# A change to a kernel

A Trainium2 kernel in raw Bass. Each change is traced through the code before it is run; then its result is given, and at the end why.

## The inputs

From the reference program:

~~~python
D_MODEL = 1024
BATCH = 1
SEQ = 256
DEPTH = 2
RMS_EPS = 1e-5
SSD_EXPAND = 2
SSD_INNER = SSD_EXPAND * D_MODEL
SSD_HEAD_DIM = 64
SSD_HEADS = SSD_INNER // SSD_HEAD_DIM
SSD_STATE = 128
SSD_GROUPS = 4
SSD_HPG = SSD_HEADS // SSD_GROUPS
SSD_CONV = 4
SSD_CHUNK = 128
SSD_CONV_CH = SSD_INNER + 2 * SSD_GROUPS * SSD_STATE
ATTN_HEAD_DIM = 128
ATTN_KV_HEADS = D_MODEL // ATTN_HEAD_DIM
ATTN_PATTERNS = ((128, 1), (512, 4), (2048, 16))
ATTN_N_PAT = len(ATTN_PATTERNS)
ATTN_Q_HEADS = ATTN_N_PAT * ATTN_KV_HEADS
ATTN_OUT = ATTN_KV_HEADS * ATTN_HEAD_DIM
ATTN_BLOCK = 128
ROPE_THETA = 500000.0
ROPE_DIM = ATTN_HEAD_DIM // 4
FFN_HIDDEN = -(-8 * D_MODEL // (3 * 256)) * 256
_SEGMENTS = (SSD_INNER, SSD_CONV_CH, SSD_HEADS, ATTN_Q_HEADS * ATTN_HEAD_DIM,
             ATTN_OUT, ATTN_OUT, D_MODEL, D_MODEL)
IN_SPLITS = tuple(int(s) for s in np.cumsum(_SEGMENTS)[:-1])
N_IN = int(sum(_SEGMENTS))
PLE_DIM = 256
MIX_WIDTH = D_MODEL
RET_HEAD_DIM = 128
def setup_inputs(seed=0):
    out = dict(first_inputs(seed))
    for name, value in second_inputs(seed + 1).items():
        if name != "x":
            out[name + "_2"] = value
    return out
def setup_inputs(seed=0):
    import zlib
    import numpy as np
    out = dict(_drawn_inputs(seed))
    spreads = {}
    factors = {'d_skip': 4.931,
     'ssd_norm': 2.779,
     'ret_norm_g_2': 5.82,
     'q_norm_g_2': 8.0,
     'k_norm_g_2': 8.0,
     'ple_norm_g_2': 4.488,
     'rel_bias_2': 6.977}
    for name, (base, spread) in spreads.items():
        noise = np.random.default_rng([zlib.crc32(name.encode()), seed]).standard_normal(out[name].shape)
        drawn = base * np.exp(spread * noise) if base else spread * noise
        out[name] = __import__('jax').numpy.asarray(drawn.astype(out[name].dtype))
    for name, factor in factors.items():
        out[name] = (out[name] * factor).astype(out[name].dtype)
    return out
~~~

## The kernel

This version passes the check below. Parts that the changes do not touch are left out, as marked.

~~~python
from contextlib import ExitStack
import numpy as np
import concourse.bass as bass
from concourse import mybir
F32 = mybir.dt.float32
F32R = mybir.dt.float32r
U16 = mybir.dt.uint16
ALU = mybir.AluOpType
ACT = mybir.ActivationFunctionType
AX = mybir.AxisListType
P = 128
D = 1024
KD = D // P
S = 256
T = S // P
L = 2
INNER, GROUPS, STATE = 2048, 4, 128
HEADS = 32
HPG = HEADS // GROUPS
HD = INNER // HEADS
TAPS = 4
FFN = 2816
KF = FFN // P
EPS1, EPS2 = 1e-5, 1e-6
NEG = -1e30
SCALE = float(P) ** -0.5
PATTERNS = ((128, 1), (512, 4), (2048, 16))
NPAT = len(PATTERNS)
BUCKETS, MAX_DIST = 32, 2048
REV = S + P
RING = 3
CH = 2048
W_COLS = 512
# ... lines 34 to 37 left out
DT_AT = 5120
NT1 = len(TILES1)
SSD_AT = 2 * NT1
ATT_AT = SSD_AT + INNER // 256
OUT_AT = ATT_AT + D // 256
GU_AT = OUT_AT + D // 256
NGU = FFN // 256
DOWN_AT = GU_AT + 2 * NGU
SINGLES = 4
DOWN_FULL = (KF - SINGLES) // 2
# ... lines 48 to 50 left out
FULL_AT = DOWN_AT + SINGLES
PAIRED1 = (OUT_AT - 1, GU_AT - 1, CHUNKS1 - 1)
QUARTERS = ((0, 0), (1, 0), (0, 1), (1, 1))
ACT_TILE = [sum(name[0] not in "xBC" for name in TILES1[:i + 1]) for i in range(NT1)]
VEC_TILE = [sum(name[0] in "xBC" for name in TILES1[:i + 1]) for i in range(NT1)]
# ... lines 56 to 58 left out
PLE_AT = 12
OUT2_AT = 2 * NT2 + 1
GATE_AT = OUT2_AT + D // 256
# ... lines 62 to 64 left out
C_MIX, C_FFN, C_CW, C_CB, C_SN = 0, 8, 16, 112, 136
C_DTB, C_AL, C_DS, C_WDT = 152, 184, 216, 248
N_PAR1 = C_WDT + KD * HEADS
C_NG, C_YW, C_QN, C_KN, C_FG, C_PT = 0, 8, 16, 17, 18, 26
N_PAR2 = C_PT + 2 * S
N_PAR = max(N_PAR1, N_PAR2)
K_ID, K_GAIN, K_TRI, K_LATER, K_STEPS, K_MASK = 0, 136, 144, 272, 400, 528
K_ROPE1 = K_MASK + NPAT * S
K_KDEC = K_ROPE1 + 2 * T * 32
K_HEAD = K_KDEC + 4
N_CONST1 = K_HEAD + HEADS
K_ROPE2 = 0
K_DECAY = K_ROPE2 + 2 * T * P
K_QPOW = K_DECAY + 4 * P
N_CONST2 = K_QPOW + 4 * P
VCH1, SCH1 = 70, 4
def tile_chunk(i):
    return 2 * i + (2 * i >= PLE_AT)
class Chain:
    def __init__(self, sem):
        self.sem, self.base, self.n = sem, 0, 0
    def start(self, base):
        self.base, self.n = base, 0
    def then(self, eng, ins):
        ins.then_inc(self.sem, 1)
        self.n += 1
        eng.wait_ge(self.sem, self.base + self.n)
class Signal:
    def __init__(self, sem, per):
        self.sem, self.per = sem, per
    def at(self, layer, n):
        return layer * self.per + n
def bc(ap, *shape):
    return ap.to_broadcast([P, *shape])
def build(nc, stream, pars, const1, const2, onehot, relb, final_g, ple_g, w_x, out, rev):
    ctx = ExitStack()
    with ctx:
        def sb(name, shape, dt=F32):
            return ctx.enter_context(nc.sbuf_tensor(name, shape, dt))
        def sem(name):
            return ctx.enter_context(nc.semaphore(name))
        W = sb("w_raw", [P, RING, CH])
        WH = sb("w_high", [P, RING, CH], F32R)
        WL = sb("w_low", [P, RING, CH], F32R)
# ... lines 109 to 125 left out
        X = sb("scratch", [P, 16384])
        ps = ctx.enter_context(nc.psum_tensor("ps", [P, 8, 512], F32))
# ... lines 128 to 136 left out
        at = [0]
        def cut(n, start=None):
            if start is None:
                start, at[0] = at[0], at[0] + n
            return X[:, start:start + n]
        def early(name, part, tile, n, dt=F32):
            at_byte = b_at + (part * 24 + tile) * S * 4
            return nc.alloc_sbuf_tensor_at(name, [P, n], dt, offset=at_byte)
# ... lines 145 to 148 left out
        EM = [early(f"ssd_decay{i}", 1, 16 + 4 * i, HPG * P)[:, :].rearrange("p (e l) -> p e l", e=HPG)
              for i in range(2)]
        DR = [early(f"decay_rows{t}", 1, 8 + 4 * t, HPG * P, F32R) for t in range(T)]
        def words(name, at_col, shape):
            return nc.alloc_sbuf_tensor_at(name, [P, *shape], U16, offset=x_at + at_col * 4)
        BC0 = cut(2048)
        BC = BC0.rearrange("p (j s) -> p j s", j=8)
        gate_s = BC0.rearrange("p (t n) -> p t n", t=T)
        Y0 = cut(2048)
        Y = [Y0[:, i * 1024:(i + 1) * 1024].rearrange("p (t n) -> p t n", t=T) for i in range(2)]
        gate_a = Y0.rearrange("p (t n) -> p t n", t=T)
        BTOK_AT = at[0]
# ... lines 161 to 164 left out
        Q_AT = at[0]
# ... lines 166 to 169 left out
        ac_words = [Q0[:, 1024 + i * 512:1536 + i * 512].bitcast(U16).rearrange("p (n h) -> p n h", h=2) for i in range(2)]
        act_half = [words(f"act_halves{i}", i * 512, [1024]) for i in range(2)]
        act_turn = [words(f"act_turned_halves{i}", 1024 + i * 512, [8, P]) for i in range(2)]
        actT = Q0[:, 2048:3072].rearrange("p (i n) -> p i n", i=2)
        actT_words = [Q0[:, 2048 + i * 512:2560 + i * 512].bitcast(U16).rearrange("p (n h) -> p n h", h=2) for i in range(2)]
        E_AT = at[0]
# ... lines 176 to 203 left out
        at[0] = 0
# ... lines 205 to 220 left out
        MV_AT = at[0]
# ... lines 222 to 225 left out
        ST_AT = at[0]
        sT = cut(1024).rearrange("p (t h n) -> p t h n", t=T, h=4)
        V2 = cut(2048)
        ev2 = [V2[:, i * 1024:(i + 1) * 1024].rearrange("p (t n) -> p t n", t=T) for i in range(2)]
# ... lines 230 to 233 left out
        ret_half = [words(f"ret_halves{n}", (ST_AT, MV_AT)[n], [2 * T * 512])[:, :] for n in range(2)]
# ... lines 235 to 247 left out
        def tiny(n):
            sat[0] += n
            return small[:, sat[0] - n:sat[0]]
# ... lines 251 to 285 left out
        def signal(name, per):
            return Signal(sem(name), per)
# ... lines 288 to 290 left out
        step_ps = signal("step_ps", 5)
        bc_ps = signal("bc_ps", 2)
        xt_ps = signal("xt_ps", GROUPS)
        row_ps = signal("row_ps", 2 * GROUPS)
        state_ps = signal("state_ps", GROUPS)
        yd_ps = signal("yd_ps", 2 * GROUPS)
        off_ps = signal("off_ps", GROUPS)
        yt_ps = signal("yt_ps", 2 * GROUPS)
        qk_ps = signal("qk_ps", 1)
        qk_split = signal("qk_split", 7)
        qk_turned = [signal("qk_turned0", 16 * 4), signal("qk_turned1", 16 * 3)]
        score_ps = signal("score_ps", 8)
        pt_ps = signal("pt_ps", 8)
        o_ps = signal("o_ps", 8)
        act_split = signal("act_split", NGU)
        act_turned = signal("act_turned", 16 * NGU)
        t0_done = signal("t0_done", 1)
        att_done = signal("att_done", 3)
        out_done = signal("out_done", 3)
        down_done = signal("down_done", 3)
        tile_out = signal("tile_out", ACT_TILE[-1])
        start_high = signal("start_high", 4)
        merged_high = signal("merged_high", 4)
        ffn_high = signal("ffn_high", 4)
        start_squared = signal("start_squared", 1)
        ffn_squared = signal("ffn_squared", 1)
        start_root = signal("start_root", 1)
        ffn_root = signal("ffn_root", 1)
        rinv_out = signal("rinv_out", 1)
        conv_first = signal("conv_first", 6)
        conv_act = signal("conv_act", 6)
# ... lines 322 to 336 left out
        act_whole = signal("act_whole", NGU)
# ... lines 338 to 369 left out
        act_rows = signal("act_rows", NGU)
# ... lines 371 to 375 left out
        ret_split = signal("ret_split", 2)
# ... lines 377 to 401 left out
        rotated = signal("rotated", 2)
# ... lines 403 to 428 left out
        XT = (2, 5, 8, 11)
        ZT = (6, 9, 12, 14)
        QK = (("k0", 3, 1, 15), ("q0", 7, 1, 21), ("q2", 10, 1, 27), ("q4", 13, 1, 33),
              ("k1", 17, 1, 44), ("q1", 19, 0, 46), ("q3", 20, 2, 46), ("q5", 21, 1, 47))
        QK_SPLIT = (12, 20, 26, 32, 42, 44, 46)
        QK_MERGE = (14, 24, 30, 34, 46, 47, 48)
        QK_LAST = 47
        CONV_AT = 4
        HEAD_AT = (36, 38, 40, 42, 48, 50, 52, 54)
        assert [TILES1.index(q[0]) for q in QK] == [q[1] for q in QK]
        assert all(TILES1[i] == f"x{g}" for g, i in enumerate(XT)) and all(TILES1[i] == f"z{g}" for g, i in enumerate(ZT))
        RET_SPLIT, RET_MERGE = (6, 8), (9, 11)
        def tok(t):
            return slice(t * P, (t + 1) * P)
        def four(ap):
            return ap.rearrange("p (j n) -> p j n", j=4)
        def words_of(ap):
            return ap.rearrange("p t n -> p (t n)").bitcast(U16).rearrange("p (n h) -> p n h", h=2)
        def half_of(i):
            return slice(i * 512, (i + 1) * 512)
        def part_of(w, c, i):
            return w[:, c, i * CH // 2:(i + 1) * CH // 2]
        @block.sync
        def _(sp):
            def load_h(q):
                t, i = QUARTERS[q]
                sp.dma_start(h[:, t, half_of(i)], w_x[t * P:(t + 1) * P, half_of(i)]).then_inc(h_loaded[q], 16)
            def load_rows(l, g, t):
                if g == 0:
                    sp.wait_ge(rows_masked.sem, rows_masked.at(l, 1))
                    sp.wait_ge(cumt_out.sem, cumt_out.at(l, 1))
                else:
                    sp.wait_ge(row_ps.sem, row_ps.at(l, 2 * (g - 1) + t + 1))
                n = t * 2 * HEADS + g * 2 * HPG
                sp.dma_start(DR[t][0:2, :].bitcast(F32), cumT[n:n + 2 * HPG, :].bitcast(F32)).then_inc(rows_loaded[t].sem, 16)
            def turn_qk(l, c):
                for n, at_c in enumerate(QK_SPLIT):
                    if c == at_c + 3:
                        sp.wait_ge(qk_split.sem, qk_split.at(l, n + 1))
                        sp.dma_start_transpose(qk_turn[n].rearrange("p (m r) -> p m r", r=P), qk_half[n])\
                            .then_inc(qk_turned[n % 2].sem, 16)
            def load(idx, slot, block, off, n):
                sp.wait_ge(split_done, idx + 1)
                sp.dma_start(W[:, slot, 0:n], stream[bass.ds(block * P, P), off:off + n]).then_inc(w_loaded[slot], 16)
            def load_half(c, i, loaded):
                sp.dma_start(part_of(W, c, i), stream[c * P:(c + 1) * P, i * CH // 2:(i + 1) * CH // 2]).then_inc(loaded, 16)
            load_h(0)
            load_h(1)
# ... lines 477 to 481 left out
            load_half(1, 1, w_loaded[1])
            sp.dma_start(par[:, :], pars[0:P, :]).then_inc(par_loaded, 16)
            for l in range(L):
                for c in range(1, 70):
# ... lines 486 to 488 left out
                    if l == 0 and c == 2:
                        sp.dma_start(con[:, K_TRI:N_CONST1], const1[:, K_TRI:N_CONST1]).then_inc(masks_loaded, 16)
                    for g, i in enumerate(XT):
                        for t in range(T):
                            if c == (13 if g == 0 else 2 * i + 6 + 2 * t):
                                load_rows(l, g, t)
                sp.wait_ge(ffn_weighted.sem, ffn_weighted.at(l, 4))
                sp.dma_start(par[:, :], pars[bass.ds((l + 1) * P, P), :]).then_inc(par_loaded, 16)
                for c in range(70, CHUNKS1 + 1):
                    k = c - DOWN_AT
                    if c < DOWN_AT:
                        load(l * CHUNKS1 + c, c % RING, l * BLOCKS1 + c, 0, CH)
                    elif c < FULL_AT:
                        load(l * CHUNKS1 + c, c % RING, l * BLOCKS1 + DOWN_AT + k // 2, k % 2 * D, D)
                    else:
                        load(l * CHUNKS1 + c, c % RING, l * BLOCKS1 + c - SINGLES // 2, 0, CH)
                    for j in range(NGU):
                        if c == GU_AT + 2 * j + 8:
                            sp.wait_ge(act_split.sem, act_split.at(l, j + 1))
                            sp.dma_start_transpose(act_turn[j % 2][:, :, :], act_half[j % 2][:, :]).then_inc(act_turned.sem, 16)
            sp.wait_ge(merged_rows.sem, merged_rows.at(L - 1, 4))
            sp.dma_start(M0, final_g).then_inc(final_loaded, 16)
            sp.dma_start(c2, const2).then_inc(tables_loaded, 16)
            sp.dma_start(rev_in[:, 0:REV], onehot).then_inc(rev_loaded, 16)
            sp.dma_start(rev_in[:, REV:REV + 4], relb).then_inc(rev_loaded, 16)
            for l in range(L):
                for c in range(l == 0, CHUNKS2):
                    k = l * CHUNKS2 + c
                    load(BASE2 + k, k % RING, L * BLOCKS1 + k, 0, CH)
                    for n in range(2):
                        if c == RET_SPLIT[n] + 3:
                            sp.wait_ge(ret_split.sem, ret_split.at(l, n + 1))
                            sp.dma_start_transpose(ret_back[n].rearrange("p (m r) -> p m r", r=P), ret_half[n])\
                                .then_inc(ret_turned[n].sem, 16)
                    if l + 1 < L and c == GATE_AT + 2:
                        sp.wait_ge(ret_weighted.sem, ret_weighted.at(l, T))
                        sp.dma_start(par[:, :], pars[bass.ds((l + L + 1) * P, P), :]).then_inc(par_loaded, 16)
            for q, (t, i) in enumerate(QUARTERS):
                sp.wait_ge(out_ready, q + 1)
                sp.dma_start(out[t * P:(t + 1) * P, half_of(i)], h[:, t, half_of(i)]).then_inc(stored, 16)
            sp.wait_ge(par_loaded, 2 * L * 16)
            sp.wait_ge(stored, 4 * 16)
        @block.tensor
        def _(pe):
            def products(o, hi, lo, whi, wlo, start, stop, **kw):
                nc.tensor.matmul(o, hi, whi, start=start, stop=False, **kw)
                nc.tensor.matmul(o, hi, wlo, start=False, stop=False, **kw)
                return nc.tensor.matmul(o, lo, whi, start=False, stop=stop, **kw)
            def turn(o, i):
                return nc.tensor.transpose(o, i, ident)
            pe.wait_ge(late_loaded, 16)
            def start_turn(l, q):
                t, i = QUARTERS[q]
                if l:
                    pe.wait_ge(start_h.sem, start_h.at(l - 1, q + 1))
                else:
                    pe.wait_ge(h_loaded[q], 16)
                if q >= 2:
                    pe.wait_ge(start_weighted.sem, start_weighted.at(l, q - 1))
                for j in range(4):
                    last = turn(ps[:, 4 + q % 2, tok(j)], h[:, t, tok(4 * i + j)])
                last.then_inc(start_cols.sem, 1)
            def merged_turn(l, q):
                t, i = QUARTERS[q]
                pe.wait_ge(merged_rows.sem, merged_rows.at(l, q + 1))
                for j in range(4):
                    last = turn(ps[:, 4 + q, tok(j)], rows[:, t, tok(4 * i + j)])
                last.then_inc(merged_cols.sem, 1)
            def ffn_turn(l, q):
                t, i = QUARTERS[q]
                pe.wait_ge(ffn_h.sem, ffn_h.at(l, q + 1))
                pe.wait_ge(merged_ready.sem, merged_ready.at(l, q + 1))
                for j in range(4):
                    last = turn(ps[:, 4 + q, tok(j)], h[:, t, tok(4 * i + j)])
                last.then_inc(ffn_cols.sem, 1)
# ... lines 564 to 737 left out
            def tiles_of(c):
                if c < ATT_AT:
                    return 2 * (c - SSD_AT), 2 * (c - SSD_AT) + 1
                if c < OUT_AT:
                    return 16 + 2 * (c - ATT_AT), 17 + 2 * (c - ATT_AT)
                if c < GU_AT:
                    return 2 * (c - OUT_AT), 2 * (c - OUT_AT) + 1
                if c < FULL_AT:
                    return (c - DOWN_AT,)
                return SINGLES + 2 * (c - FULL_AT), SINGLES + 2 * (c - FULL_AT) + 1
            def chunk(l, c):
# ... lines 749 to 796 left out
                    def wait_for(t, ks):
                        if ks[0] == 0:
                            pe.wait_ge(tile_out.sem, tile_out.at(l, ACT_TILE[-1] - 1 + t))
                        pe.wait_ge(y_ready.sem, y_ready.at(l, 2 * (ks[0] // 4) + t + 1))
                    by_rows(parts, (0, 1, 2, 3), bH, bL, 0, 15, wait_for, t0_done=t0_done)
                elif c < OUT_AT:
                    def wait_for(t, ks):
                        if ks[0] == 16:
                            pe.wait_ge(ssd_gated.sem, ssd_gated.at(l, t + 1))
                        pe.wait_ge(o_ready.sem, o_ready.at(l, ks[1] - 15))
# ... lines 807 to 811 left out
                    def wait_for(t, ks):
                        pe.wait_ge(merged_ready.sem, merged_ready.at(l, 2 * (ks[0] // 4) + t + 1))
# ... lines 814 to 818 left out
                elif c < DOWN_AT:
                    j, half = (c - GU_AT) // 2, (c - GU_AT) % 2
                    b = 2 * (j % 2)
                    if j >= 2 and half == 0:
                        pe.wait_ge(act_rows.sem, act_rows.at(l, j - 1))
                    for t in range(T):
                        if c in (GU_AT, GU_AT + 1):
# ... lines 826 to 833 left out
                else:
                    def wait_for(t, ks):
                        if c == DOWN_AT and t == 1:
                            pe.wait_ge(act_rows.sem, act_rows.at(l, NGU - 1))
                        pe.wait_ge(act_ready.sem, act_ready.at(l, ks[-1] // 2 + 1))
                    if c in PAIRED1:
# ... lines 840 to 850 left out
            def heads_to_cols(o, src):
                for hh in range(4):
                    for t in range(T):
                        last = turn(ps[:, o + hh // 2, (hh % 2) * S + t * P:(hh % 2) * S + (t + 1) * P], src[:, t, tok(hh)])
                return last
            def ret_turn(l):
                pe.wait_ge(mpt_out.sem, mpt_out.at(l, 1))
                for t in range(T):
                    pe.wait_ge(merged_rows.sem, merged_rows.at(L + l, t + 1))
                    for j in range(4):
                        last = turn(ps[:, 4 + t, tok(j)], rows2[:, t, tok(j)])
                    last.then_inc(merged_cols.sem, 1)
            def mem_turn(l):
                for t in range(T):
                    pe.wait_ge(merged_rows.sem, merged_rows.at(L + l, T + t + 1))
                    for j in range(4):
                        last = turn(ps[:, 4 + t, tok(j)], rows2[:, t, tok(4 + j)])
                    last.then_inc(merged_cols.sem, 1)
            def gate_turn(l, q):
                t, i = QUARTERS[q]
                pe.wait_ge(ffn_h.sem, ffn_h.at(L + l, q + 1))
                for j in range(4):
                    last = turn(ps[:, 4 + q, tok(j)], h[:, t, tok(4 * i + j)])
                last.then_inc(ffn_cols.sem, 1)
            def before2(l, c):
# ... lines 876 to 899 left out
                if c == 11:
                    pe.wait_ge(normed.sem, normed.at(l, 1))
                    pe.wait_ge(kv_out.sem, kv_out.at(l, 1))
                    heads_to_cols(4, ev2[1]).then_inc(mo_t_ps.sem, 1)
                if c == 12:
                    pe.wait_ge(normed.sem, normed.at(l, 2))
                    pe.wait_ge(s_decayed.sem, s_decayed.at(l, 1))
                    heads_to_cols(6, ev2[0]).then_inc(mo_t_ps.sem, 1)
                if c == 13:
                    pe.wait_ge(mo_t_out.sem, mo_t_out.at(l, 1))
# ... lines 910 to 980 left out
                    def wait_for(t, ks):
                        if ks[0] == 0:
                            pe.wait_ge(tile2_out.sem, tile2_out.at(l, NT2 - 1 + t))
                        if ks[0] < 4:
                            pe.wait_ge(merged_ready.sem, merged_ready.at(L + l, t + 1))
                        else:
                            pe.wait_ge(merged_ready.sem, merged_ready.at(L + l, T + t + 1))
# ... lines 988 to 993 left out
                    def wait_for(t, ks):
                        pe.wait_ge(ffn_ready.sem, ffn_ready.at(L + l, 2 * (ks[0] // 4) + t + 1))
# ... lines 996 to 1006 left out
        def _(act):
            chain = scalar_chain
            def done(l, c, base=0):
                act.wait_ge(products_done, l * CHUNKS1 + c + 1 + RING)
            def split_high(l, c):
                n = D if DOWN_AT <= c < FULL_AT else CH
                act.wait_ge(w_loaded[c % RING], (l * (CHUNKS1 // RING) + c // RING + 1) * 16)
                act.wait_ge(products_done, l * CHUNKS1 + c + 1)
                nc.scalar.activation(WH[:, c % RING, 0:n], W[:, c % RING, 0:n], ACT.Copy).then_inc(high_ready, 1)
            def squared(q):
                t, i = QUARTERS[q]
                return nc.scalar.activation(rows[:, t, half_of(i)], h[:, t, half_of(i)], ACT.Square,
                                            accum_out=squares4[:, q:q + 1])
            def high(q, src):
                t, i = QUARTERS[q]
                return nc.scalar.activation(uH[:, 4 * i:4 * i + 4, tok(t)], four(src), ACT.Copy)
            def start_to_high(l, q):
                act.wait_ge(start_weighted.sem, start_weighted.at(l, q + 1))
                high(q, colsF[:, q, :]).then_inc(start_high.sem, 1)
            def ffn_to_high(l, q):
                act.wait_ge(ffn_weighted.sem, ffn_weighted.at(l, q + 1))
                high(q, colsF[:, q, :]).then_inc(ffn_high.sem, 1)
            act.dma_start(con[:, 0:K_TRI], const1[:, 0:K_TRI]).then_inc(late_loaded, 16)
            act.wait_ge(set_up, 1)
            for l in range(L):
# ... lines 1032 to 1042 left out
                else:
                    start_to_high(l, 0)
                    start_to_high(l, 1)
                    act.wait_ge(half_loaded[0], 16)
                    nc.scalar.activation(part_of(WH, 0, 0), part_of(W, 0, 0), ACT.Copy).then_inc(half_high, 1)
                    act.wait_ge(w_loaded[0], 16)
                    nc.scalar.activation(part_of(WH, 0, 1), part_of(W, 0, 1), ACT.Copy).then_inc(high_ready, 1)
                    squared(0)
                    squared(1)
                    start_to_high(l, 2)
                    act.wait_ge(half_loaded[1], 16)
                    nc.scalar.activation(part_of(WH, 1, 0), part_of(W, 1, 0), ACT.Copy).then_inc(half_high, 1)
                start_to_high(l, 3)
                if l == 0:
                    act.wait_ge(w_loaded[1], 16)
                    nc.scalar.activation(part_of(WH, 1, 1), part_of(W, 1, 1), ACT.Copy).then_inc(high_ready, 1)
                if l:
                    act.wait_ge(start_h.sem, start_h.at(l - 1, 4))
# ... lines 1061 to 1066 left out
                act.wait_ge(step_ps.sem, step_ps.at(l, 1))
                nc.scalar.activation(dtT[0:2 * HEADS, :], ps[0:2 * HEADS, 4, 0:S], ACT.Copy).then_inc(dtt_out.sem, 1)
                act.wait_ge(step_ps.sem, step_ps.at(l, 2))
                nc.scalar.activation(rinv_rows, ps[:, 5, 0:S], ACT.Copy).then_inc(rinv_out.sem, 1)
                for c in range(4, CHUNKS1):
                    split_high(l, c)
# ... lines 1073 to 1136 left out
                    if c == 10:
                        act.wait_ge(step_ps.sem, step_ps.at(l, 5))
                        nc.scalar.activation(cumT[:, :], ps[:, 5, 0:P], ACT.Copy).then_inc(cumt_out.sem, 1)
                    if c == 10:
                        act.wait_ge(bc_ps.sem, bc_ps.at(l, 1))
                        nc.scalar.activation(btok, four(ps[:, 4, :]), ACT.Copy).then_inc(btok_out.sem, 1)
                    for n in range(7):
                        if c == QK_MERGE[n]:
# ... lines 1145 to 1158 left out
                    for g, i in enumerate(XT):
                        if c == 2 * i + 8:
                            act.wait_ge(state_ps.sem, state_ps.at(l, g + 1))
                            if g:
                                act.wait_ge(off_ps.sem, off_ps.at(l, g))
                            nc.scalar.activation(state, ps[:, 6, :], ACT.Copy).then_inc(state_out.sem, 1)
                        for t, at_c in ((0, 2 * i + 7), (1, 2 * i + 9)):
                            if c == at_c:
# ... lines 1167 to 1194 left out
                    for n, s in enumerate(HEAD_AT):
                        if c == s + 4:
                            act.wait_ge(pt_ps.sem, pt_ps.at(l, n + 1))
                            if n:
                                act.wait_ge(o_ps.sem, o_ps.at(l, n))
                            nc.scalar.activation(pT, ps[:, 7, 0:S + P], ACT.Copy).then_inc(pt_out.sem, 1)
                        if c == s + 5:
                            act.wait_ge(o_ps.sem, o_ps.at(l, n + 1))
                            nc.scalar.activation(bH[:, 16 + n, :], ps[:, 6, 0:S], ACT.Copy).then_inc(o_high.sem, 1)
                    if c in (OUT_AT, OUT_AT + 1):
                        for q in ((0, 1, 2) if c == OUT_AT else (3,)):
# ... lines 1206 to 1214 left out
                    if c == GU_AT + 1:
                        ffn_to_high(l, 3)
                    if c == GU_AT + 2:
                        act.wait_ge(ffn_h.sem, ffn_h.at(l, 4))
                        squared(2)
                        squared(3).then_inc(ffn_squared.sem, 1)
                    if c == GU_AT + 3:
                        act.wait_ge(ffn_sum.sem, ffn_sum.at(l, 1))
                        nc.scalar.activation(ssum, ssum, ACT.Sqrt, bias=eps1, scale=1.0 / D).then_inc(ffn_root.sem, 1)
                    for j in range(NGU):
                        if c == GU_AT + 2 * j + 4:
                            done(l, GU_AT + 2 * j + 1)
                            if j >= 2:
                                act.wait_ge(act_rows.sem, act_rows.at(l, j - 1))
                            if j == 0:
                                act.wait_ge(ffn_rinv.sem, ffn_rinv.at(l, 1))
                            b = 2 * (j % 2)
                            for t in range(T):
                                ins = nc.scalar.activation(sg[:, j % 2, t, :], ps[:, b + t, 0:256], ACT.Silu, scale=rinv_ff[:, t:t + 1])
                            ins.then_inc(gate_act.sem, 1)
                        if c == GU_AT + 2 * j + 5:
                            act.wait_ge(act_rows.sem, act_rows.at(l, j + 1))
                            nc.scalar.activation(act_half[j % 2][:, :].rearrange("p (h n) -> p h n", h=2),
                                                 ac_words[j % 2].rearrange("p n h -> p h n"), ACT.Copy).then_inc(act_split.sem, 1)
                        if c == GU_AT + 2 * j + 7:
                            act.wait_ge(act_turned.sem, act_turned.at(l, 16 * (j + 1)))
                            if j >= 2:
                                act.wait_ge(act_ready.sem, act_ready.at(l, j - 1))
                            nc.scalar.activation(actT_words[j % 2].rearrange("p n h -> p h n"),
                                                 act_turn[j % 2][:, :, :].rearrange("p (h m) n -> p h (m n)", h=2), ACT.Copy)\
                                .then_inc(act_whole.sem, 1)
                        if c == GU_AT + 2 * j + 8:
                            act.wait_ge(act_whole.sem, act_whole.at(l, j + 1))
                            nc.scalar.activation(bH[:, 2 * j:2 * j + 2, :], actT[:, j % 2, :].rearrange("p (i s) -> p i s", i=2),
                                                 ACT.Copy).then_inc(act_high.sem, 1)
                assert chain.n == SCH1, chain.n
            chain.start(L * SCH1)
            def split2_high(l, c):
                n = l * CHUNKS2 + c
                act.wait_ge(w_loaded[n % RING], ((BASE2 + n) // RING + 1) * 16)
                act.wait_ge(products_done, BASE2 + n + 1)
                nc.scalar.activation(WH[:, n % RING, :], W[:, n % RING, :], ACT.Copy).then_inc(high_ready, 1)
            def done2(l, c):
                act.wait_ge(products_done, l * CHUNKS2 + (BASE2 + c + 1 + RING))
            def squared_quarter(q):
                t, i = QUARTERS[q]
                return nc.scalar.activation(dump[q], h[:, t, half_of(i)], ACT.Square, accum_out=squares4[:, q:q + 1])
            def start2_to_high(l, q):
                act.wait_ge(start_weighted.sem, start_weighted.at(L + l, q + 1))
                high(q, cols2[:, q, :]).then_inc(start_high.sem, 1)
            def start2_squared(l, q):
                act.wait_ge(start_h.sem, start_h.at(L + l - 1, q + 1))
                squared_quarter(q).then_inc(squared2.sem, 1)
            def gate_to_high(l, q):
                act.wait_ge(ffn_cols.sem, ffn_cols.at(L + l, q + 1))
                high(q, ps[:, 4 + q, :]).then_inc(ffn_high.sem, 1)
            def gate_sigmoid(l, q):
                t, i = QUARTERS[q]
                if q < 3:
                    act.wait_ge(down_done.sem, down_done.at(L + l, q + 1))
                else:
                    done2(l, CHUNKS2 - 1)
                act.wait_ge(ffn_rinv.sem, ffn_rinv.at(L + l, 1))
                nc.scalar.activation(sg2[:, t, half_of(i)], ps[:, 2 * t + i, :], ACT.Sigmoid, scale=rinv_g[:, t:t + 1])\
                    .then_inc(gate2_out.sem, 1)
            def tile2(l, i):
# ... lines 1281 to 1287 left out
                if name == "mk":
                    act.wait_ge(ret_split.sem, ret_split.at(l, 2))
                elif name == "mq":
                    act.wait_ge(ret_split.sem, ret_split.at(l, 1))
                    act.wait_ge(kdec_ready.sem, kdec_ready.at(l, 1))
                elif name in ("rz", "mz"):
# ... lines 1294 to 1303 left out
            def emb_to_rows(l, t):
                if t == 0:
                    act.wait_ge(ple_done.sem, ple_done.at(l, 1))
                else:
                    done2(l, PLE_AT)
                act.wait_ge(qd_ready.sem, qd_ready.at(l, 1))
                nc.scalar.activation(emb[:, t, :], ps[:, 2 * t:2 * t + 2, :].rearrange("p b n -> p (b n)"), ACT.Copy)\
                    .then_inc(emb_out.sem, 1)
            for l in range(L):
# ... lines 1313 to 1334 left out
                for c in range(2, CHUNKS2):
# ... lines 1336 to 1341 left out
                    if c == 18:
                        act.wait_ge(mix_ps.sem, mix_ps.at(l, 5))
                        nc.scalar.activation(mpT0, four(ps[:, 5, :]), ACT.Copy)
                        nc.scalar.activation(mpT1, ps[:, 6:8, :].rearrange("p b (j s) -> p (b j) s", j=2), ACT.Copy).then_inc(mpt_out.sem, 1)
                        for t in range(T):
                            act.wait_ge(ret_weighted.sem, ret_weighted.at(l, t + 1))
                            nc.scalar.activation(uH[:, 0:4, tok(t)], four(cols2[:, 2 + t, :]), ACT.Copy).then_inc(merged_high.sem, 1)
                    if c == 19:
                        tile2(l, 7)
# ... lines 1351 to 1361 left out
                        act.wait_ge(start2_sum.sem, start2_sum.at(l, 2))
                        nc.scalar.activation(ssum, ssum, ACT.Sqrt, bias=eps2, scale=1.0 / D).then_inc(start2_root.sem, 1)
                    if c % 2 == 0 and 4 <= c <= 12:
                        tile2(l, c // 2 - 2)
                    if c == 5 and l == 0:
                        act.wait_ge(rev_ps, 1)
                        for b in range(2):
                            ins = nc.scalar.activation(rev_rows[:, 2 * b:2 * b + 2, :], ps[:, 4 + 2 * b:6 + 2 * b, 0:REV], ACT.Copy)
                        ins.then_inc(rev_out, 1)
                        act.wait_ge(rev_out, 1)
                        act.dma_start(rev, rev_rows.rearrange("p h j -> p (h j)")).then_inc(rev_stored, 16)
                    if c == 8 and l == 0:
                        act.wait_ge(rev_stored, 16)
                        act.dma_start(bias, bass.AP(rev.tensor, P - 1, [[4 * REV - 1, P], [REV, 4], [1, S]])).then_inc(bias_loaded, 16)
                    for n in range(2):
                        if c == RET_SPLIT[n]:
                            act.wait_ge(rotated.sem, rotated.at(l, n + 1))
                            nc.scalar.activation(ret_half[n].rearrange("p (h n) -> p h n", h=2),
                                                 words_of(ev2[n]).rearrange("p n h -> p h n"), ACT.Copy).then_inc(ret_split.sem, 1)
                        if c == RET_MERGE[n]:
                            act.wait_ge(ret_turned[n].sem, ret_turned[n].at(l, 16))
                            for t in range(T):
                                ins = nc.scalar.activation(
                                    (rkT, rqT)[n][:, :, tok(t)].bitcast(U16).rearrange("p j (r h) -> p h j r", h=2),
                                    ret_back[n].rearrange("p (h t j r) -> p h t j r", h=2, t=T, j=4)[:, :, t], ACT.Copy)
                            ins.then_inc(ret_t_out.sem, 1)
                    if c == 10:
                        act.wait_ge(mix_ps.sem, mix_ps.at(l, 1))
                        nc.scalar.activation(kvs, four(ps[:, 4, :]), ACT.Copy).then_inc(kv_out.sem, 1)
                    for n, at_c in enumerate((11, 13, 16)):
                        if c == at_c:
                            act.wait_ge(head_sum.sem, head_sum.at(l, n + 1))
                            nc.scalar.activation(head_ss[n], head_ss[n], ACT.Sqrt, bias=eps2, scale=1.0 / P).then_inc(head_root.sem, 1)
                    if c == 14:
# ... lines 1396 to 1407 left out
                    if c == 20:
                        for t in range(T):
                            act.wait_ge(merged_cols.sem, merged_cols.at(L + l, T + t + 1))
                            nc.scalar.activation(uH[:, 4:8, tok(t)], four(ps[:, 4 + t, :]), ACT.Copy).then_inc(merged_high.sem, 1)
                        for t in range(T):
                            act.wait_ge(emb_out.sem, emb_out.at(l, t + 1))
# ... lines 1414 to 1435 left out
        def _(pool):
            pool.wait_ge(late_loaded, 16)
            pool.wait_ge(masks_loaded, 16)
            nc.gpsimd.tensor_copy(steps_r[:, :], steps)
            nc.gpsimd.tensor_copy(tri_r[:, :], tri)
            nc.gpsimd.tensor_copy(later_r[:, :], later).then_inc(ones_ready, 1)
            for l in range(L):
                pool.wait_ge(step_ps.sem, step_ps.at(l, 1))
                pool.wait_ge(set_up, 1)
                for t in range(T):
                    ins = nc.gpsimd.tensor_tensor(out=DR[t][:, :].rearrange("p (e l) -> p e l", e=HPG),
                                                  in0=bc(con[:, K_ID + 1:K_ID + 1 + P].unsqueeze(1), HPG, P),
                                                  in1=bc(never.unsqueeze(2), HPG, P), op=ALU.mult)
                ins.then_inc(rows_masked.sem, 1)
                for n in range(7):
                    pool.wait_ge(roped.sem, roped.at(l, n + 1))
                    if n == 3:
                        pool.wait_ge(group_root.sem, group_root.at(l, 3))
                    if n == 4:
                        pool.wait_ge(state_out.sem, state_out.at(l, GROUPS))
                    if n == 6:
                        pool.wait_ge(qk_out.sem, qk_out.at(l, 5))
                    nc.gpsimd.tensor_copy(qk_half[n].rearrange("p (h n) -> p h n", h=2),
                                          words_of(ev[QK[n][2]]).rearrange("p n h -> p h n")).then_inc(qk_split.sem, 1)
            def by_head(a):
                return a.rearrange("p (h n) -> p h n", h=4)
            pool.wait_ge(tables_loaded, 16)
            for l in range(L):
                pool.wait_ge(rotated.sem, rotated.at(l, 1))
                nc.gpsimd.tensor_tensor(out=by_head(kdec), in0=by_head(ev2[0][:, 0, :]), in1=bc(kdec_c.unsqueeze(2), 4, P),
                                        op=ALU.mult).then_inc(kdec_ready.sem, 1)
                pool.wait_ge(ret_t_out.sem, ret_t_out.at(l, 2))
                nc.gpsimd.tensor_tensor(out=qdT, in0=rqT[:, :, P:S], in1=qpow, op=ALU.mult).then_inc(qd_ready.sem, 1)
        @block.vector
        def _(dve):
            chain = vector_chain
            def tt(o, a, b, op):
                return nc.vector.tensor_tensor(out=o, in0=a, in1=b, op=op)
            def split_low(l, c):
                n = D if DOWN_AT <= c < FULL_AT else CH
                dve.wait_ge(high_ready, l * CHUNKS1 + c + 1)
                tt(WL[:, c % RING, 0:n], W[:, c % RING, 0:n], WH[:, c % RING, 0:n].bitcast(F32), ALU.subtract).then_inc(split_done, 1)
            def quarter(q, of=(0, 1, 2, 3)):
                t, i = QUARTERS[q]
                return ps[:, of[2 * t + i], :]
            def start_add(l, q):
                t, i = QUARTERS[q]
                if q < 3:
                    dve.wait_ge(down_done.sem, down_done.at(l - 1, q + 1))
                else:
                    dve.wait_ge(products_done, l * CHUNKS1 + RING)
                nc.vector.scalar_tensor_tensor(out=h[:, t, half_of(i)], in0=quarter(q, (6, 7, 2, 3)), scalar=rinv_ff[:, t:t + 1],
                                               in1=h[:, t, half_of(i)], op0=ALU.mult, op1=ALU.add).then_inc(start_h.sem, 1)
            def weighted(q, src, gain):
                i = QUARTERS[q][1]
                return tt(four(colsF[:, q, :]), four(src), bc(gain[:, 4 * i:4 * i + 4].unsqueeze(2), 4, P), ALU.mult)
            def low(q, src):
                t, i = QUARTERS[q]
                u = uH[:, 4 * i:4 * i + 4, tok(t)].bitcast(F32)
                return tt(uL[:, 4 * i:4 * i + 4, tok(t)], four(src), u, ALU.subtract)
            def start_weigh(l, q):
                dve.wait_ge(start_cols.sem, start_cols.at(l, q + 1))
                weighted(q, ps[:, 4 + q % 2, :], par[:, C_MIX:C_MIX + KD] if l else gain0).then_inc(start_weighted.sem, 1)
            def start_low(l, q):
                dve.wait_ge(start_high.sem, start_high.at(l, q + 1))
                low(q, colsF[:, q, :]).then_inc(start_ready.sem, 1)
            def merge(l, q):
                t, i = QUARTERS[q]
                if q < 3:
                    dve.wait_ge(att_done.sem, att_done.at(l, q + 1))
                else:
                    dve.wait_ge(products_done, l * CHUNKS1 + OUT_AT + RING)
                chain.then(dve, tt(gate_a[:, t, half_of(i)], gate_a[:, t, half_of(i)], quarter(q), ALU.mult))
                tt(rows[:, t, half_of(i)], gate_a[:, t, half_of(i)], gate_s[:, t, half_of(i)], ALU.add).then_inc(merged_rows.sem, 1)
            def merged_low(l, q):
                dve.wait_ge(merged_high.sem, merged_high.at(l, q + 1))
                low(q, ps[:, 4 + q, :]).then_inc(merged_ready.sem, 1)
            def ffn_add(l, q):
                t, i = QUARTERS[q]
                if q < 3:
                    dve.wait_ge(out_done.sem, out_done.at(l, q + 1))
                else:
                    dve.wait_ge(products_done, l * CHUNKS1 + GU_AT + RING)
                tt(h[:, t, half_of(i)], h[:, t, half_of(i)], quarter(q), ALU.add).then_inc(ffn_h.sem, 1)
            def ffn_weigh(l, q):
                dve.wait_ge(ffn_cols.sem, ffn_cols.at(l, q + 1))
                weighted(q, ps[:, 4 + q, :], par[:, C_FFN:C_FFN + KD]).then_inc(ffn_weighted.sem, 1)
            def ffn_low(l, q):
                dve.wait_ge(ffn_high.sem, ffn_high.at(l, q + 1))
                low(q, colsF[:, q, :]).then_inc(ffn_ready.sem, 1)
# ... lines 1526 to 1555 left out
            for l in range(L):
# ... lines 1557 to 1601 left out
                def two(a):
                    return a.rearrange("p (t n) -> p t n", t=T)
                for c in range(4, CHUNKS1):
# ... lines 1605 to 1674 left out
                        def heads(a):
                            return a.rearrange("p (e d) -> p e d", e=HPG)
# ... lines 1677 to 1788 left out
                    for j in range(NGU):
                        if c == GU_AT + 2 * j + 4:
                            dve.wait_ge(gate_act.sem, gate_act.at(l, j + 1))
                            if j >= 2:
                                dve.wait_ge(act_split.sem, act_split.at(l, j - 1))
                            b = 2 * (j % 2)
                            for t in range(T):
                                ins = tt(ac[:, j % 2, :, t, :], sg[:, j % 2, t, :].rearrange("p (k n) -> p k n", k=2),
                                         ps[:, b + t, 256:512].rearrange("p (k n) -> p k n", k=2), ALU.mult)
                            ins.then_inc(act_rows.sem, 1)
                        if c == GU_AT + 2 * j + 8:
                            dve.wait_ge(act_high.sem, act_high.at(l, j + 1))
# ... lines 1801 to 1804 left out
            def heads8(a):
                return a.rearrange("p t (h n) -> p t h n", h=4)
            def by_head(a):
                return a.rearrange("p (t h) -> p t h", t=T)
            def split2_low(l, c):
                n = l * CHUNKS2 + c
                dve.wait_ge(high_ready, BASE2 + n + 1)
                tt(WL[:, n % RING, :], W[:, n % RING, :], WH[:, n % RING, :].bitcast(F32), ALU.subtract).then_inc(split_done, 1)
            def gate_add(l, q, ready):
                t, i = QUARTERS[q]
                dve.wait_ge(emb_ready.sem, emb_ready.at(l, 1))
                dve.wait_ge(gate2_out.sem, gate2_out.at(l, q + 1))
                chain.then(dve, tt(sg2[:, t, half_of(i)], sg2[:, t, half_of(i)], emb[:, t, half_of(i)], ALU.mult))
                tt(h[:, t, half_of(i)], h[:, t, half_of(i)], sg2[:, t, half_of(i)], ALU.add).then_inc(ready, 1)
            def start2_add(l, q):
                if l:
                    gate_add(l - 1, q, start_h.sem)
                else:
                    start_add(L, q)
            def start2_weigh(l, q):
                i = QUARTERS[q][1]
                dve.wait_ge(start_cols.sem, start_cols.at(L + l, q + 1))
                tt(four(cols2[:, q, :]), four(ps[:, 4 + q % 2, :]), bc(gains[:, 4 * i:4 * i + 4].unsqueeze(2), 4, P), ALU.mult)\
                    .then_inc(start_weighted.sem, 1)
            def start2_low(l, q):
                dve.wait_ge(start_high.sem, start_high.at(L + l, q + 1))
                low(q, cols2[:, q, :]).then_inc(start_ready.sem, 1)
            def out2_add(l, q):
                t, i = QUARTERS[q]
                if q < 3:
                    dve.wait_ge(out_done.sem, out_done.at(L + l, q + 1))
                else:
                    dve.wait_ge(products_done, l * CHUNKS2 + (BASE2 + GATE_AT + RING))
                if l:
                    ins = tt(h[:, t, half_of(i)], h[:, t, half_of(i)], quarter(q), ALU.add)
                else:
                    ins = nc.vector.scalar_tensor_tensor(out=h[:, t, half_of(i)], in0=h[:, t, half_of(i)], scalar=fix[:, t:t + 1],
                                                         in1=quarter(q), op0=ALU.mult, op1=ALU.add)
                ins.then_inc(ffn_h.sem, 1)
            def gate_low(l, q):
                dve.wait_ge(ffn_high.sem, ffn_high.at(L + l, q + 1))
                low(q, ps[:, 4 + q, :]).then_inc(ffn_ready.sem, 1)
            def normalised(l, n, src):
                dve.wait_ge(head_root.sem, head_root.at(l, n + 1))
                chain.then(dve, nc.vector.reciprocal(head_ss[n], head_ss[n]))
                return tt(heads8(src), heads8(src), bc(by_head(head_ss[n]).unsqueeze(3), T, 4, P), ALU.mult)
            dve.wait_ge(tables_loaded, 16)
            for l in range(L):
# ... lines 1853 to 1868 left out
                for c in range(2, CHUNKS2):
# ... lines 1870 to 1883 left out
                    if c == 17:
                        dve.wait_ge(tile2_out.sem, tile2_out.at(l, NT2 - 1))
                        for t in range(T):
                            tt(rows2[:, t, 0:512], rt[:, t, :], ev2[1][:, t, :], ALU.mult).then_inc(merged_rows.sem, 1)
                    if c == 18:
                        for t in range(T):
# ... lines 1890 to 1936 left out
                    for n, at_c in enumerate((5, 7)):
                        if c == at_c:
                            dve.wait_ge(tile2_out.sem, tile2_out.at(l, n + 1))
                            half = P // 2
                            for t in range(T):
# ... lines 1942 to 1945 left out
                                ins = tt(xx, xx, rr, ALU.add)
                            ins.then_inc(rotated.sem, 1)
                    if c == 12:
                        dve.wait_ge(mix_ps.sem, mix_ps.at(l, 2))
# ... lines 1950 to 1957 left out
                    for n, at_c in enumerate((11, 13)):
                        if c == at_c:
                            normalised(l, n, ev2[1 - n]).then_inc(normed.sem, 1)
                    for n, at_c in enumerate((13, 14)):
                        if c == at_c:
# ... lines 1963 to 2018 left out
    def table(theta, width):
        half = width // 2
        inv = np.float32(theta) ** (-np.arange(half, dtype=np.float32) / np.float32(half))
        ang = (pos[:, None] * inv.astype(np.float32)[None, :]).astype(np.float32)
        c, s = np.cos(ang), np.sin(ang)
        both = [np.concatenate([c, c], 1), np.concatenate([-s, s], 1)]
        return [b.reshape(T, P, width).transpose(1, 0, 2).reshape(P, T * width) for b in both]
# ... lines 2026 to 2043 left out
def by_tile(w, start):
    t = w[:, start:start + 512].reshape(2, 4, P, 512)
    return t.transpose(0, 2, 1, 3).reshape(2, P, CH)
def by_rows(w):
    return w.reshape(-1, 2, P, D).transpose(0, 2, 1, 3).reshape(-1, P, CH)
def by_pairs(w):
    t = w.reshape(2, 4, P, 2, NGU, 256).transpose(4, 0, 2, 1, 3, 5)
    return t.reshape(2 * NGU, P, CH)
def columns(v):
    return v.reshape(-1, P).T
# ... lines 2054 to 2096 left out
def kernel(**inputs):
    import concourse.bacc as bacc
    from concourse.bass_utils import run_bass_kernel_spmd
    arrays = lay_out({k: np.asarray(v) for k, v in inputs.items()})
    nc = bacc.Bacc("TRN2", target_bir_lowering=False, num_devices=1, dynamic_dma_scratch_size=1024)
    args = {n: nc.dram_tensor(f"in_{n}", a.shape, F32, kind="ExternalInput").ap() for n, a in arrays.items()}
    out = nc.dram_tensor("out", (S, D), F32, kind="ExternalOutput").ap()
    rev = nc.dram_tensor("rev", (P, 4 * REV), F32, kind="Internal").ap()
    args["w_x"] = args.pop("x")
    build(nc, out=out, rev=rev, **args)
    r = run_bass_kernel_spmd(nc, [{f"in_{n}": a for n, a in arrays.items()}], core_ids=[0])
    return r.results[0]["out"].reshape(1, S, D)
~~~

## The check

Each version is built for the chip and then run in the instruction-level simulator with its race detector on. The run must end, and the outputs must be finite and agree with the reference within bounds. A version can fail by a data race, a semaphore race, a deadlock, NaN or inf, wrong values, a read of memory that it has not written, or a refusal by the build. The simulator fills memory that was never written with NaN and refuses most reads of bytes that still belong to an earlier tile.

## Change 1, to the kernel above

~~~diff
--- before.py
+++ after.py
@@ -1232,10 +1232,6 @@
                             for t in range(T):
                                 ins = nc.scalar.activation(sg[:, j % 2, t, :], ps[:, b + t, 0:256], ACT.Silu, scale=rinv_ff[:, t:t + 1])
                             ins.then_inc(gate_act.sem, 1)
-                        if c == GU_AT + 2 * j + 5:
-                            act.wait_ge(act_rows.sem, act_rows.at(l, j + 1))
-                            nc.scalar.activation(act_half[j % 2][:, :].rearrange("p (h n) -> p h n", h=2),
-                                                 ac_words[j % 2].rearrange("p n h -> p h n"), ACT.Copy).then_inc(act_split.sem, 1)
                         if c == GU_AT + 2 * j + 7:
                             act.wait_ge(act_turned.sem, act_turned.at(l, 16 * (j + 1)))
                             if j >= 2:
@@ -1374,10 +1370,6 @@
                         act.wait_ge(rev_stored, 16)
                         act.dma_start(bias, bass.AP(rev.tensor, P - 1, [[4 * REV - 1, P], [REV, 4], [1, S]])).then_inc(bias_loaded, 16)
                     for n in range(2):
-                        if c == RET_SPLIT[n]:
-                            act.wait_ge(rotated.sem, rotated.at(l, n + 1))
-                            nc.scalar.activation(ret_half[n].rearrange("p (h n) -> p h n", h=2),
-                                                 words_of(ev2[n]).rearrange("p n h -> p h n"), ACT.Copy).then_inc(ret_split.sem, 1)
                         if c == RET_MERGE[n]:
                             act.wait_ge(ret_turned[n].sem, ret_turned[n].at(l, 16))
                             for t in range(T):
@@ -1457,6 +1449,12 @@
                         pool.wait_ge(qk_out.sem, qk_out.at(l, 5))
                     nc.gpsimd.tensor_copy(qk_half[n].rearrange("p (h n) -> p h n", h=2),
                                           words_of(ev[QK[n][2]]).rearrange("p n h -> p h n")).then_inc(qk_split.sem, 1)
+                for j in range(NGU):
+                    pool.wait_ge(act_rows.sem, act_rows.at(l, j + 1))
+                    if j >= 2:
+                        pool.wait_ge(act_whole.sem, act_whole.at(l, j - 1))
+                    nc.gpsimd.tensor_copy(act_half[j % 2][:, :].rearrange("p (h n) -> p h n", h=2),
+                                          ac_words[j % 2].rearrange("p n h -> p h n")).then_inc(act_split.sem, 1)
             def by_head(a):
                 return a.rearrange("p (h n) -> p h n", h=4)
             pool.wait_ge(tables_loaded, 16)
@@ -1464,6 +1462,10 @@
                 pool.wait_ge(rotated.sem, rotated.at(l, 1))
                 nc.gpsimd.tensor_tensor(out=by_head(kdec), in0=by_head(ev2[0][:, 0, :]), in1=bc(kdec_c.unsqueeze(2), 4, P),
                                         op=ALU.mult).then_inc(kdec_ready.sem, 1)
+                for n in range(2):
+                    pool.wait_ge(rotated.sem, rotated.at(l, n + 1))
+                    nc.gpsimd.tensor_copy(ret_half[n].rearrange("p (h n) -> p h n", h=2),
+                                          words_of(ev2[n]).rearrange("p n h -> p h n")).then_inc(ret_split.sem, 1)
                 pool.wait_ge(ret_t_out.sem, ret_t_out.at(l, 2))
                 nc.gpsimd.tensor_tensor(out=qdT, in0=rqT[:, :, P:S], in1=qpow, op=ALU.mult).then_inc(qd_ready.sem, 1)
         @block.vector
~~~

### Trace

1. The diff, in order.
   - ACT hunk 1 removes the copy `ac_words[j % 2]` to `act_half[j % 2]`, with its wait on `act_rows` and its increment of `act_split`.
   - ACT hunk 2 removes the copy `words_of(ev2[n])` to `ret_half[n]` at c = 6 and 8, with its wait on `rotated` and its increment of `ret_split`.
   - Pool hunk 1 adds the eleven `act_half` copies per layer after the seven qk copies. They wait on `act_rows`, and from j = 2 on `act_whole`.
   - Pool hunk 2 adds the two `ret_half` copies after `kdec`, each waiting on `rotated`.
   - No PSUM bank, shape or allocation changes.

2. Are the new operands legal on Pool? Both sides are SBUF U16 views of 1024 or 2048 elements per partition. The source steps 2 U16, which is 4 bytes. No PSUM operand appears. A U16 value stays below 2^24, so fp32 arithmetic copies it exactly. The existing `qk_half` copy has the same form. Each copy stays in its own partitions, so the Trainium skill's warning in "GPSIMD Engine Reference" about one Q7 core reading another core's partitions does not apply between these copies.

3. Who produces the source of the first new copy? DVE writes `ac[j % 2]` for both t, and `ins.then_inc(act_rows.sem, 1)` follows. Pool waits `act_rows.at(l, j + 1)`: in layer 0 that is 1, 6 and 11 for j = 0, 5 and 10; in layer 1 it is 12, 17 and 22. The first t has no increment of its own, but the DVE queue is in order and the last one increments. The removed ACT wait used the same count.

4. Can DVE overwrite `ac` while Pool reads it? For j >= 2, DVE has `dve.wait_ge(act_split.sem, act_split.at(l, j - 1))`. At j = 2 it needs 1, which is Pool's copy of j = 0. At j = 10 it needs 9, the copy of j = 8. Both name the same slot. Pool's increment fires on completion, so the old guard now waits on the right engine.

5. Can Pool overwrite `act_half[j % 2]` while the transpose of j-2 reads it? ACT used to be held by `act_turned` at `GU_AT + 2 * j + 7` before the later copy. Pool now waits `act_whole.at(l, j - 1)`: 1 at j = 2, 4 at j = 5, 9 at j = 10. The ACT instruction giving count j-1 follows `act_wait` on `act_turned.at(l, 16 * (j - 1))`, the full 16 for transpose j-2. The source read is therefore over.

6. What of the transpose destination `act_turn[j % 2]`? SP waits `act_split.at(l, j + 1)` before writing it. The earlier ACT copy followed ACT's read of slot j-2 by program order. That order is gone, but `act_whole` at j-1 is incremented by exactly that read, and Pool's increment comes after it. This pair holds also.

7. For j = 0 and 1 no `act_whole` wait exists. Words 0 to 2047 of `X` hold `act_half` and `act_turn`, on top of `BC0` and `gate_s`. The last printed read of `gate_s` is DVE's `merge`, ahead of `ffn_add` and the FFN. DVE's later `act_rows` also follows ACT's `gate_act`, so earlier ACT writes there are finished before Pool starts. In layer 1, Pool's j = 0 needs `act_rows` 12, which follows ACT's completed waits for all layer 0 transposes. This overlap is ordered.

8. Does Pool's place create a cycle? Pool's earlier qk waits end by about c = 46, before the GU chunks. Copy j needs `act_rows` from c = GU_AT+2j+4 and `act_whole` of j-2 from GU_AT+2j+3, both earlier than SP's transpose at GU_AT+2j+8. The last copy needs DVE at GU_AT+24, while the layer runs to GU_AT+34. Layer 1's Pool wait on `step_ps` starts after that without anything in layer 0 depending on it. No cycle appears.

9. The second group: are `ev2` values ready and kept? DVE's `ins.then_inc(rotated.sem, 1)` comes at c = 5 and 7; Pool waits counts 1 and 2, then 3 and 4. ACT overwrites for `mk` wait `ret_split.at(l, 2)`, and for `mq` wait `ret_split.at(l, 1)` plus `kdec_ready`. These waits were kept, and Pool now raises those counts. SP's transposes wait `ret_split.at(l, n + 1)` as before. Pool then waits `ret_t_out` 2, which needs both transposes, so both copies must precede it, and they do.

10. Is `ret_half[n]` itself free when Pool writes? It covers 1024 words at `ST_AT` and at `MV_AT`. Reuse in layer 1: PE uses of the mixing tiles in layer 0 precede the layer 1 products, then `tile2_out`, `rotated` and Pool. The transposes of layer 0 were finished before `ret_t_out` 2, which Pool itself waited. This closes the layer carry.

11. Which ACT order could be lost? Count 2 used to be raised at c = 8, after `act.wait_ge(rev_stored, 16)` in layer 0. Pool's second copy waits only `rotated` 2, which stems from ACT's `tile2` at c = 6. Does `rev_rows`, read by the DMA launched at c = 5, share `MV_AT`, or does `ret_back[1]` share it? The cut of `rev_rows` is left out. The first copy never waited on `rev_stored` before, at c = 6, so `ST_AT` is not at issue. The second cannot be decided from the printed lines; no printed alias shows a clash.

12. Is a count met by mixed engines? `act_split` and `ret_split` are each raised once per copy, now only by Pool: 22 and 4 in all. `act_whole` is raised only by ACT. The `chain.n` assertions are untouched, since none of the moved copies used `chain`.

13. Weighing: the riskiest new access with printed lines is Pool's reuse of `act_half` and, through `act_split`, SP's reuse of `act_turn`; `pool.wait_ge(act_whole.sem, act_whole.at(l, j - 1))` closes both. The remaining doubt is a data race through an unseen alias of `rev_rows`. The forecast is a pass.

Verdict before the run: it passes the check (chance of passing: 77 in 100).

### Result

The version failed with a semaphore race.

~~~text
SemaphoreRace: SP (I-285) increments semaphore 125:act_turned from 16 to 32 and is not ordered after Activation (I-9547)'s wait for it >= 16, which can be met by SP (I-279) (incremented it to 16) and also by this update: on hardware the wait may pass after either.
~~~

## Trying a fix

The message concerns layer 0: SP's transpose of j = 1 raises `act_turned` from 16 to 32, unordered with ACT's wait for 16, which the j = 0 transpose meets. The two transposes' completions are not ordered with each other either. Before the change, at `c = GU_AT + 7` ACT made that wait in the j = 0 pass, then issued the `act_split` copy of j = 1, which released SP's second transpose. The moved Pool copy has no `act_whole` wait at j = 1. From j = 2 on, its count j - 1 covers only ACT's wait for transpose j - 2, so every later pair has the same slip. Copy j needs `act_whole` at j, which follows ACT's wait for transpose j - 1. Waiting in Pool restores the lost order in one place.

~~~diff
--- before.py
+++ after.py
@@ -1452,6 +1452,6 @@
                 for j in range(NGU):
                     pool.wait_ge(act_rows.sem, act_rows.at(l, j + 1))
-                    if j >= 2:
-                        pool.wait_ge(act_whole.sem, act_whole.at(l, j - 1))
+                    if j:
+                        pool.wait_ge(act_whole.sem, act_whole.at(l, j))
                     nc.gpsimd.tensor_copy(act_half[j % 2][:, :].rearrange("p (h n) -> p h n", h=2),
                                           ac_words[j % 2].rearrange("p n h -> p h n")).then_inc(act_split.sem, 1)
~~~

Each `act_split` increment from j = 1 now follows ACT's wait on the preceding transpose, so SP's next increment does too. Layer 1's first copy is ordered through `gate_act` and `act_rows`. No cycle appears: `act_whole` j comes at `GU_AT + 2 * j + 5`, before SP's transpose at `GU_AT + 2 * j + 8`. `ret_turned` has a semaphore per n. The remaining risk is an unseen alias of `ret_half[1]`, such as `rev_rows`, which the first fault could have hidden. Chance of passing: 83 in 100.

The patched version passed the check.

The run confirms that the added order removes the semaphore race and that no second fault shows in the simulator; the patched version was not run on a chip. The patch cures the fault. It gives up the overlap of Pool's copy j with transpose j - 1, which the version before the change did not have either. Waiting in SP before the transpose would be another place. The feared alias of `rev_rows` raised no error.

## Why change 1 failed

An increment that a wait for at least a count did not count, but that can help to meet it in place of one that it counted, must be ordered after that wait or after the increments that it counted. The check's race detector applies this rule to each transpose on `act_turned`. ACT's program order protected these lines before the change, since the wait for one transpose stood ahead of the copy that released the next.

The Trainium skill's "DMA: Bandwidth & Descriptors" gives the reason on a chip: with two DMAs in flight on one semaphore, early increments of the second can help to meet the wait for the first, and stale data was seen on trn2. A chip could thus merge an incomplete `act_turn[0]`; the failing version was not run there.

The trace in hindsight. No step visited `act.wait_ge(act_turned.sem, act_turned.at(l, 16 * (j + 1)))` as a wait on a semaphore shared by successive transposes. Step 12 checked `act_split`, `ret_split` and `act_whole` for mixed increments and left `act_turned` out.

Step 5 came closest: it noted that ACT "used to be held by `act_turned`" before its later copy, but used this only for the reuse of `act_half`. Reuse of a slot needs distance two; the shared semaphore needed distance one. Step 5's "the full 16 for transpose j-2" and "The source read is therefore over" were false, because increments of transpose j-1 could help to meet that count. So was step 13's claim that the `act_whole` wait "closes both".

Putting j = 0 and j = 1 through `if j >= 2:` shows that SP can issue both transposes before ACT's first wait. The neighbouring `qk_turned[n % 2]` and `ret_turned[n]` already use separate semaphores.

Step 5's `act_wait` is a slip for `act.wait_ge`. The remaining doubt, `rev_rows` in steps 11 and 13, did not materialise: the patched version keeps that moved copy and passed the check.

To carry over. When a copy that gates a DMA moves to another engine, check every semaphore that DMA increments: the old engine's program order may have kept the next DMA behind the wait for the previous one, and slot guards two trips back do not replace it on a shared semaphore.
